# A change to a kernel

A Trainium2 kernel in Tile. Each change is traced through the code before it is run; then its result is given, and at the end why.

## The inputs

From the reference program:

~~~python
D_MODEL = 1024
BATCH = 1
SEQ = 512
DEPTH = 2
CHUNK = 64
Q_BLOCK = 128
PLE_DIM = 256
MLA_HEADS = 4
MLA_NOPE = 64
MLA_ROPE = 32
MLA_V = 64
MLA_Q_RANK = 192
MLA_KV_RANK = 128
ROPE_THETA = 10000.0
DIFF_HEADS = 4
DIFF_QK = 64
DIFF_V = 2 * DIFF_QK
SB_HEADS = 4
SB_D = 64
REL_BUCKETS = 32
REL_MAX_DIST = 128
N_EXPERTS = 16
N_GROUPS = 4
EXPERTS_PER_GROUP = N_EXPERTS // N_GROUPS
TOP_K = 2
D_EXPERT = 512
MLA_IN = MLA_Q_RANK + MLA_KV_RANK + MLA_ROPE
DIFF_IN = 2 * DIFF_HEADS * 2 * DIFF_QK + DIFF_HEADS * DIFF_V
SB_IN = 3 * SB_HEADS * SB_D
D_IN = MLA_IN + DIFF_IN + SB_IN
D_MIX = MLA_HEADS * MLA_V + DIFF_HEADS * DIFF_V + SB_HEADS * SB_D
DEEPNORM_ALPHA = (2 * DEPTH) ** 0.25
DEEPNORM_BETA = (8 * DEPTH) ** -0.25
EPS = 1e-5
NEG_INF = -1e30
kernel_name = "hybrid_chunk_causal_mla_diff_stickbreak_moe"
~~~

The reference program's inputs, by name, type and shape:

~~~text
x: float32 [1, 512, 1024]
p: float32 [2, 1, 512, 256]
positions: int32 [1, 512]
w_in: float32 [2, 1024, 2656]
mla_q_norm: float32 [2, 192]
mla_w_uq: float32 [2, 192, 384]
mla_kv_norm: float32 [2, 128]
mla_w_ukv: float32 [2, 128, 512]
diff_lambda_q1: float32 [2, 64]
diff_lambda_k1: float32 [2, 64]
diff_lambda_q2: float32 [2, 64]
diff_lambda_k2: float32 [2, 64]
diff_subln: float32 [2, 128]
rel_bias: float32 [32, 4]
w_o: float32 [2, 1024, 1024]
ln1_g: float32 [2, 1024]
ln1_b: float32 [2, 1024]
router_w: float32 [1024, 16]
router_b: float32 [16]
w_gate: float32 [2, 16, 1024, 512]
w_up: float32 [2, 16, 1024, 512]
w_down: float32 [2, 16, 512, 1024]
ple_proj: float32 [2, 256, 1024]
ple_gate: float32 [2, 1024, 1024]
ln2_g: float32 [2, 1024]
ln2_b: float32 [2, 1024]
~~~

## The kernel

This version passes the check below. Parts that the changes do not touch are left out, as marked.

~~~python
import math
from contextlib import ExitStack
from fractions import Fraction
import concourse.bass as bass
import concourse.tile as tile
from concourse import mybir
from concourse._compat import with_exitstack
F32 = mybir.dt.float32
F32R = mybir.dt.float32r
BF = mybir.dt.bfloat16
I32 = mybir.dt.int32
U32 = mybir.dt.uint32
AF = mybir.ActivationFunctionType
OP = mybir.AluOpType
# ... lines 15 to 17 left out
L, S, D, NT = 2, 512, 1024, 4
NE, DE = 16, 512
ALPHA = (2 * L) ** 0.25
LINE = 640
CAP = 112
# ... lines 23 to 34 left out
def constants():
# ... lines 36 to 51 left out
    for x in range(LINE):
        rel = x - 511
        onehot[[b for t, b in STEPS if t is None or rel >= t][-1], x] = 1.0
# ... lines 55 to 67 left out
def tile_kernel(ctx, tc, A, out):
    nc = tc.nc
    V, SC, PE, G = nc.vector, nc.scalar, nc.tensor, nc.gpsimd
    f32 = lambda ap: ap.bitcast(F32)
    one = ctx.enter_context(tc.tile_pool(name="one", bufs=1))
    w2 = ctx.enter_context(tc.tile_pool(name="w2", bufs=5))
    w4 = ctx.enter_context(tc.tile_pool(name="w4", bufs=4))
    sm = ctx.enter_context(tc.tile_pool(name="sm", bufs=4))
    ps = ctx.enter_context(tc.tile_pool(name="ps", bufs=2, space=bass.MemoryType.PSUM))
    dr = ctx.enter_context(tc.tile_pool(name="dr", bufs=1, space=bass.MemoryType.DRAM))
    FLEX = (10, 13)
    MRING = [(4, 6), (14, 15), (5, 7)]
    TEMP = 11
    LAST = 8
    TPOS = 3
    SLOTS = [i for i in range(15) if i not in (*FLEX, TEMP, LAST)]
    RA = one.tile([128, len(SLOTS), 2048], F32R, name="RA")
    NRAW = 3
    RAW = one.tile([128, NRAW, 2048], F32, name="RAW")
    VB = one.tile([128, 4096], F32, name="VB")
    CT = one.tile([128, C_KEEP], F32, name="CT")
    IDB = one.tile([128, 128], BF, name="IDB")
    STB = one.tile([128, 128], BF, name="STB")
    CHB = one.tile([128, 64], BF, name="CHB")
    IOB = one.tile([128, 128], BF, name="IOB")
    TRB = one.tile([128, 128], BF, name="TRB")
    ONB = one.tile([128, 128], BF, name="ONB")
# ... lines 95 to 100 stand in the diff
    lnp = ctx.enter_context(tc.tile_pool(name="lnp", bufs=1))
    RW = one.tile([128, 8, 32], F32R, name="RW")
    RB = one.tile([128, 16], F32, name="RB")
    ID = CT[:, C_ID:C_ID + 128]
    col = lambda k: CT[:, k:k + 1]
    bias_d = dr.tile([4, 128, 1280], F32, name="bias_d")
    row_d = dr.tile([4, LINE], F32, name="row_d")
    line_d = dr.tile([4, 128, LINE], F32, name="line_d")
    tab_d = dr.tile([3, 16, 512], F32, name="tab_d")
# ... lines 110 to 116 stand in the diff
    def trp():
        return ps.tile([128, 4, 128], F32, tag="tr", name="trp")
    def after(later, earlier, wait=mybir.DependencyClass.NoSync):
        for e in earlier:
            tc.add_manual_dep(later.ins, e.ins.name, mybir.DependencyInfo(wait, mybir.DependencyReason.DATA),
                              reason="order")
    def hint(label):
        E = mybir.EngineType
        tc.mark_branch_hint_location(label, "LikelyTaken", engines=[E.PE, E.DVE, E.Activation, E.Pool, E.SP])
    def R(slot, off, n, k=None):
        ap = (RA[:, SLOTS.index(slot)] if slot in SLOTS else state[f"slot{slot}"])[:, off:off + n]
        return ap.rearrange("p (k n) -> p k n", k=k) if k else ap
    def bc(src, n):
        return bass.AP(tensor=src.tensor, offset=src.offset, ap=[[0, 128], [1, n]])
    def column(src, n):
        return bass.AP(tensor=src.tensor, offset=src.offset, ap=[[1, n], [1, 1]])
    k512 = lambda t: t.rearrange("p (k c) -> p k c", c=512)
    k256 = lambda t: t.rearrange("p (k c) -> p k c", c=256)
    tsl = lambda t: slice(t * 128, (t + 1) * 128)
    def take(name, dtype, tag="LN"):
        state[name] = lnp.tile([128, 2048], dtype, name=name, tag=tag)
    state = {"ring": [0, 1, 2], "hold": [], "first": [], "copies": []}
    take("LN", F32)
    def raw_chunk(pieces, n):
        i = state["ring"].pop(0)
        state["ring"].append(i)
        t = (RAW[:, i] if i < NRAW else state[f"raw{i}"])[:, :n]
        for view, src in pieces:
            d = nc.sync.dma_start(view(t), src)
            state["last_load"] = d
            if state["hold"]:
                after(d, state["hold"], mybir.DependencyClass.Sync)
        return t
    def split(src, hi, lo, scale=None):
        if scale is None:
            return [SC.copy(hi, src), V.tensor_sub(lo, src, f32(hi))]
        return [SC.activation(hi, src, AF.Copy, scale=scale),
                V.scalar_tensor_tensor(lo, src, scale, f32(hi), op0=OP.mult, op1=OP.subtract)]
    def convert(raw, pair, n):
        hi, lo = R(pair[0], 0, n), R(pair[1], 0, n)
        for a in range(0, n, 1024):
            b = min(n, a + 1024)
            after(SC.copy(hi[:, a:b], raw[:, a:b]), state["copies"])
            after(V.tensor_sub(lo[:, a:b], raw[:, a:b], f32(hi[:, a:b])), state["first"])
        return hi, lo
    def chunk512(src, pair):
        hi, lo = convert(raw_chunk([(k512, src)], 2048), pair, 2048)
        return k512(hi), k512(lo)
    def mm3(o, sh, sl, mh, ml, start, stop):
        PE.matmul(o, sh, mh, start=start, stop=False)
        PE.matmul(o, sh, ml, start=False, stop=False)
        return PE.matmul(o, sl, mh, start=False, stop=stop)
    HS = (0, 1, 2, 3)
    def hT(part, k):
        return R(HS[2 * part + k // 4], (k % 4) * 512, 512)
    def rows_to_T(row, t, tags=("tr", "tr")):
        subs, his = [], []
        for g in range(2):
            p = acc(tags[g]).rearrange("p (j n) -> p j n", j=4)
            for j in range(4):
                PE.transpose(p[:, j], row[:, tsl(4 * g + j)], ID)
            hi, lo = [R(HS[2 * i + g], 0, 2048, 4)[:, :, tsl(t)] for i in range(2)]
            done = split(p, hi, lo)
            subs.append(done[1])
            his.append(done[0])
        return subs, his
    def base(t, a=0, b=1024):
        return VB[:, t * 1024 + a:t * 1024 + b]
    VD = VB[:, :2048].rearrange("p (t n) -> p t n", t=4)
    VS = VB[:, 2048:3072].rearrange("p (t n) -> p t n", t=4)
    VM = RAW[:, 2, 1024:].rearrange("p (t n) -> p t n", t=4)
    SC.dma_start(CT, A["consts"][:, :C_KEEP])
    masks = w4.tile([128, C_ALL - C_KEEP], F32, name="masks", tag="w4")
    SC.dma_start(masks, A["consts"][:, C_KEEP:])
    pos = A["positions"]
    place = lambda t: base((t + 2) % NT)
    loads = []
    for t in range(NT):
        if t == 1:
            first_raw = raw_chunk([(k256, A["w_in"][0].rearrange("(k p) c -> p k c", p=128)[:, :, 2400:2656])], 2048)
            loads.append(state["last_load"])
        d = nc.sync.dma_start(place(t), A["x"][0, tsl(t), :])
        after(d, loads[-1:] if t else [])
# ... lines 200 to 210 left out
    W_IN = [A["w_in"][l].rearrange("(k p) c -> p k c", p=128) for l in range(L)]
    def first_chunks(l):
        raw = first_raw if l == 0 else raw_chunk([(k256, W_IN[l][:, :, 2400:2656])], 2048)
        hi, lo = convert(raw, (5, 7), 2048)
        return k256(hi), k256(lo)
    def value_chunks(l):
        return [chunk512(W_IN[l][:, 4 * i:4 * i + 4, 1376:1888], ((4, 6), (5, 7))[i]) for i in range(2)]
    def layer_params(l):
        q = G if l == 0 else nc.sync
# ... lines 220 to 226 left out
        lv = w2.tile([128, 4, 64], F32, name="lv", tag="w2")
# ... lines 228 to 231 left out
        V.tensor_reduce(le, lv[:, 0:4:2], axis=AX.X, op=OP.add)
        return gq, le
    first = first_chunks(0)
    MAGIC = 1.5 * 2.0 ** 23
    def nearest(o, x, unit):
        V.tensor_scalar(o, x, MAGIC * unit, None, op0=OP.add)
        V.tensor_scalar(o, o, -MAGIC * unit, None, op0=OP.add)
    def axpy(o, x, s, y):
        V.scalar_tensor_tensor(o, x, s, y, op0=OP.mult, op1=OP.add)
    def rotary_tables():
        p64 = w2.tile([128, 64], I32, name="p64", tag="w2")
        G.dma_start(p64, bass.AP(tensor=pos.tensor, offset=pos.offset, ap=[[0, 16], [64, 8], [1, 64]]))
        ag = w4.tile([128, 10, 64], F32, name="ag", tag="w4")
        ang, t0, d1, d2, r0, hh, mm_, ll, kk = (ag[:, i] for i in range(9))
        V.tensor_copy(ang, p64)
        V.tensor_scalar(ang, ang, col(K_INV), None, op0=OP.mult)
# ... lines 248 to 260 left out
        V.tensor_scalar(ll, d1, c1[2], None, op0=OP.mult)
# ... lines 262 to 276 left out
        SC.activation(cos_t, cos_t, AF.Sin, scale=-1.0, bias=halfpi)
        V.tensor_scalar(neg_t, sin_t, -1.0, None, op0=OP.mult)
        for i, t in enumerate((cos_t, neg_t, sin_t)):
            G.dma_start(tab_d[i].rearrange("f (c n) -> (f c) n", c=8), t)
    def router_weights():
        rwr = w2.tile([128, 8, 16], F32, name="rwr", tag="w2")
        G.dma_start(rwr, A["router_w"].rearrange("(k p) e -> p k e", p=128))
        split(rwr, RW[:, :, :16], RW[:, :, 16:])
        G.dma_start(RB, bc(A["router_b"], 16))
    def bias_lines():
        relb = sm.tile([32, 4], F32, name="relb", bufs=1)
        G.dma_start(relb, A["rel_bias"])
        oneh = w4.tile([32, LINE], F32, name="oneh", tag="w4")
        G.dma_start(oneh, A["onehot"])
        ln = w4.tile([4, LINE], F32, name="ln", tag="w4")
        for a, b in ((0, 512), (512, LINE)):
            p = acc()
            PE.matmul(p[:4, :b - a], relb, oneh[:, a:b], start=True, stop=True)
# ... lines 295 to 299 left out
    def position_flag():
        prow = w2.tile([1, 512], I32, name="prow", tag="w2")
        G.dma_start(prow, bass.AP(tensor=pos.tensor, offset=pos.offset, ap=[[512, 1], [1, 512]]))
        it = w2.tile([1, 512], I32, name="it", tag="w2")
        G.iota(it, pattern=[[-1, 512]], base=0, channel_multiplier=0)
        after(V.tensor_tensor(it, it, prow, op=OP.add), state["first"])
        V.tensor_tensor(it, it, prow[:, 0:1].to_broadcast([1, 512]), op=OP.bitwise_xor)
        df = w2.tile([1, 512], F32, name="df", tag="w2")
        V.tensor_scalar(df, it, 0.0, None, op0=OP.not_equal)
        mxd = sm.tile([1, 1], F32, name="mxd", bufs=1)
        V.tensor_reduce(mxd, df, axis=AX.X, op=OP.max)
# ... lines 311 to 313 left out
    def relative_bias(flag):
        for qb in range(4):
            n = 128 * (qb + 1)
            G.dma_start(bias_d[:, :, B_AT[qb]:B_AT[qb] + n].rearrange("h p n -> p h n"),
# ... lines 318 to 320 left out
        with tc.If(odd > 0):
            kf = state["LN"][:, :1024].rearrange("p (a n) -> p a n", a=2)
            rel = state["LN"][:, 1024:].rearrange("p (a n) -> p a n", a=2)
            made = w4.tile([128, 2, 512], F32, name="made", tag="w4")
            sums = [w4.tile([128, 2, 512], F32, name="sums4", tag="w4") for _ in range(2)]
# ... lines 326 to 339 left out
            for qb in range(4):
# ... lines 341 to 344 left out
                G.memset(made[:, 0, :n], 1.0)
                for i, (_, b) in enumerate(STEPS):
                    here, beyond = made[:, i % 2, :n], made[:, 1 - i % 2, :n]
                    if i + 1 < len(STEPS):
                        G.tensor_scalar(beyond, rel[:, 0, :n], float(STEPS[i + 1][0]), None, op0=OP.is_ge)
                        G.tensor_tensor(here, here, beyond, op=OP.subtract)
# ... lines 351 to 357 left out
    for l in range(L):
# ... lines 359 to 379 left out
        ring = [(4, 6), (5, 7)]
        def turn(ring=ring):
            ring.append(ring.pop(0))
            return ring[-1]
        def in_chunk(ranges, pair=None):
# ... lines 385 to 390 left out
            hi, lo = convert(raw_chunk(pieces, 8 * n), pair or turn(), 8 * n)
# ... lines 392 to 397 left out
        def proj_qk(q0, k0, qslot, kslot, ko, pair=None):
# ... lines 399 to 423 left out
        def to_PT(P, n, eng):
# ... lines 425 to 428 left out
            src = p.rearrange("p a b -> p (a b)")[:, :n]
# ... lines 430 to 434 left out
        def attend_sb(j, heads):
            av = acc("av")
# ... lines 437 to 456 left out
        def attend_diff(h, heads, pending=None):
# ... lines 458 to 461 left out
            if h % 2 == 0:
                LN = state["LN"]
                nc.sync.dma_start(LN[:, :1280], bias_d[h])
                bias = [LN[:, B_AT[qb]:B_AT[qb] + 128 * qb + 128] for qb in range(4)]
            else:
                bt = w2.tile([128, 512], F32, name="bt", tag="w2")
                LN = state["LN"]
# ... lines 469 to 495 left out
            on = w2.tile([128, 4, 128], F32, name="on", tag="w2")
# ... lines 497 to 518 left out
        def project_mla():
# ... lines 520 to 522 left out
            split(pa1, cq[0][0], cq[0][1], gq[:, 0:1])
            sq = w4.tile([128, 2, 512], F32, name="sq", tag="w4")
# ... lines 525 to 527 left out
            split(pa2, cq[1][0], cq[1][1], gq[:, 1:2])
            SC.activation(sq[:64, 1], pa2[:64], AF.Square)
            ROPE = RAW[:, 2, :1024].rearrange("p (a n) -> p a n", a=2)
# ... lines 531 to 534 left out
            kr = w4.tile([128, 2, 512], F32, name="kr", tag="w4")
# ... lines 536 to 539 left out
            split(kr[64:96, 0], MQK[0][2][64:96], MQK[0][3][64:96])
            for h in range(1, 4):
                G.dma_start(R(h, 1024, 1024)[64:96], R(0, 1024, 1024)[64:96])
            ckg = w2.tile([128, 512], F32, name="ckg", tag="w2")
            SC.activation(ckg, pb, AF.Copy, scale=gq[:, 2:3])
            sqk = w2.tile([128, 512], F32, name="sqk", tag="w2")
            SC.activation(sqk, pb, AF.Square)
            return ROPE, (sq, sqk, ckg)
        def latent_norm(sq, sqk, ckg):
            stp = acc("s")
            for t in range(NT):
                PE.matmul(stp[:, 4 + t:5 + t], sqk[:, tsl(t)], ONF[:, :1], start=True, stop=True)
            for t in range(NT):
                PE.matmul(stp[:, t:t + 1], sq[:, 0, tsl(t)], ONF[:, :1], start=True, stop=False)
                PE.matmul(stp[:, t:t + 1], sq[:64, 1, tsl(t)], ONF[:64, :1], start=False, stop=True)
            nv = sm.tile([128, 8], F32, name="nv", bufs=1)
            V.tensor_scalar(nv[:, :4], stp[:, :4], 1.0 / 192, EPS, op0=OP.mult, op1=OP.add)
            V.tensor_scalar(nv[:, 4:], stp[:, 4:8], 1.0 / 128, EPS, op0=OP.mult, op1=OP.add)
            nr = sm.tile([128, 8], F32, name="nr", bufs=1)
            G.tensor_tensor(nr, nv, HALF, op=OP.pow)
            V.tensor_scalar(rsq[:, 0], nr[:, :4], 96 ** -0.5, None, op0=OP.mult)
            V.tensor_scalar(rsq[:, 1], nr[:, :4], -(96 ** -0.5), None, op0=OP.mult)
            dg = w2.tile([128, 4, 128], F32, name="dg", tag="w2")
            for t in range(NT):
                V.tensor_scalar(dg[:, t], ID, nr[:, 4 + t:5 + t], None, op0=OP.mult)
            prb = acc("s")
            PE.matmul(prb, ONF, dg.rearrange("p t n -> p (t n)"), start=True, stop=True)
            V.tensor_tensor(ckg, ckg, prb, op=OP.mult)
            split(ckg, ck[0], ck[1])
        def up_mla(ROPE):
            uq, ukv = A["mla_w_uq"][l], A["mla_w_ukv"][l]
            raw = raw_chunk([(lambda t: t[:, 0:384], uq[0:128]), (lambda t: t[:64, 384:768], uq[128:192]),
                             (lambda t: t[64:, 384:768], uq[0:64]), (lambda t: t[:, 768:1280], ukv)], 1280)
            UN, UR, UKV = [], [], []
            for s_ in turn():
# ... lines 575 to 578 left out
            rq = raw[:, :768].rearrange("p (k h n) -> p k h n", k=2, h=4)
            for kt in range(2):
                split(rq[:, kt, :, 64:96], UR[0][:, kt], UR[1][:, kt])
                split(rq[:, kt, :, 0:64], UN[0][:, kt], UN[1][:, kt])
            rk = raw[:, 768:].rearrange("p (h s n) -> p s h n", s=2, h=4)
            for i in range(2):
                split(rk[:, i], UKV[0][:, i], UKV[1][:, i])
            p = acc()
            for kt in range(2):
                mm3(p, m2(UR[0][:, kt]), m2(UR[1][:, kt]), cq[kt][0], cq[kt][1], kt == 0, kt == 1)
            qs = RAW[:, 2, 1024:].rearrange("p (a n) -> p a n", a=2)
# ... lines 590 to 593 left out
            split(qs[:, 0], qr_hl[0], qr_hl[1])
            for h in range(4):
                G.dma_start(R(h, 0, 1024)[64:96], R(10, 1024, 1024)[32 * h:32 * h + 32])
            return UN, UKV
        def up_rest(UN, UKV):
            for j in range(2):
                p = acc()
# ... lines 601 to 603 left out
                for o in range(2):
                    split(p[64 * o:64 * o + 64], MQK[2 * j + o][0][:64], MQK[2 * j + o][1][:64])
            for j in range(2):
                p = acc()
                mm3(p, m2(UKV[0][:, 0, 2 * j:2 * j + 2]), m2(UKV[1][:, 0, 2 * j:2 * j + 2]), ck[0], ck[1], True, True)
                for o in range(2):
                    split(p[64 * o:64 * o + 64], MQK[2 * j + o][2][:64], MQK[2 * j + o][3][:64])
            for t in range(NT):
                p = acc()
                mm3(p[:, :256], ck[0][:, tsl(t)], ck[1][:, tsl(t)], m2(UKV[0][:, 1]), m2(UKV[1][:, 1]), True, True)
                SC.copy(VM[:, t], p[:, :256])
        def attend_mla(qb):
            n = 128 * (qb + 1)
            av = acc("av").rearrange("p (j n) -> p j n", j=4)
            for j in range(2):
                pts = []
                for o in range(2):
                    h = 2 * j + o
                    s = scores(*MQK[h], qb, rows=96)
                    PE.matmul(s[:, n - 64:n], IDB, CHB, start=False, stop=True)
# ... lines 624 to 627 left out
                    P = w2.tile([128, 512], F32, name="P", tag="w2")
                    z = sm.tile([128, 1], F32, name="z")
                    exps.append(SC.activation(P[:, :n], s[:, :n], AF.Exp, bias=nb, scale=rsq[:, 0, qb:qb + 1],
# ... lines 631 to 635 left out
                for kb in range(qb + 1):
                    for o in range(2):
                        PE.matmul(av[64 * o:64 * o + 64, j], VM[:, kb, (2 * j + o) * 64:(2 * j + o + 1) * 64],
                                  pts[o][:, tsl(kb)], start=kb == 0, stop=kb == qb)
            for j in range(2):
                split(av[:, j], MIX[j][0][:, tsl(qb)], MIX[j][1][:, tsl(qb)])
# ... lines 642 to 647 left out
        def zero_sums():
            if l > 0:
                return
            zero = w4.tile([128, 1024], F32, name="zero", tag="w4")
            G.memset(zero, 0.0)
            for i in range(L):
                for t in range(NT):
                    nc.sync.dma_start(y_d[i][tsl(t), :], zero)
# ... lines 656 to 663 left out
        state["copies"] = []
# ... lines 665 to 671 left out
        state["hold"], state["first"] = [], []
        lam = SC.activation(le, le, AF.Exp)
        after(lam, sig)
        V.scalar_tensor_tensor(nlam, le[:, 1:2], -lam_init, le[:, 0:1], op0=OP.add, op1=OP.subtract)
# ... lines 676 to 685 left out
        def w_o_chunk(ks, half, pair):
            pieces = [(lambda v, i=i: k512(v)[:, i:i + 2], w_o[:, ks[i]:ks[i] + 2, half * 512:(half + 1) * 512])
                      for i in (0, 2)]
            hi, lo = convert(raw_chunk(pieces, 2048), pair, 2048)
            return {k: (k512(hi)[:, i], k512(lo)[:, i]) for i, k in enumerate(ks)}
        def project_o(WO, half, t, ks, scale, total=None):
            p = acc()
            for k in ks:
                mm3(p, MIX[k][0][:, tsl(t)], MIX[k][1][:, tsl(t)], WO[k][0], WO[k][1], k == ks[0], k == ks[-1])
            b = base(t, 512 * half, 512 * half + 512)
            if total is None:
                V.scalar_tensor_tensor(b, b, scale, p, op0=OP.mult, op1=OP.add)
            else:
                V.tensor_tensor_reduce(b, p, b, scale=scale, scalar=0.0, op0=OP.add, op1=OP.add, accum_out=total)
# ... lines 700 to 702 left out
        todo = [(half, t) for half in range(2) for t in (3, 2, 0, 1)]
        def next_weights():
            WO.append(w_o_chunk(EARLY, len(WO), wop[len(WO)]))
        for c in ORDER:
            if c == "m":
                ROPE, stats = project_mla()
                wop.append(ring[-1])
                finish()
            elif c == "r":
                ups = up_mla(ROPE)
                latent_norm(*stats)
                wop.append(ring[-1])
            elif c == "u":
                up_rest(*ups)
            elif c == "E":
                next_weights()
                for t in (3, 2):
                    nc.sync.dma_start(base(t), h_src[tsl(t), :])
                for i in range(2):
                    half, t = todo.pop(0)
                    project_o(WO[half], half, t, EARLY, ALPHA)
            else:
                finish = attend_diff(int(c), dq[int(c)], finish if c == "2" else None)
        nc.sync.dma_start(state["LN"][:, :1024], bc(A["ln1_g"][l], 1024))
        nc.sync.dma_start(state["LN"][:, 1024:], bc(A["ln1_b"][l], 1024))
        next_weights()
        for t in (0, 1):
            nc.sync.dma_start(base(t), h_src[tsl(t), :])
# ... lines 731 to 735 left out
        for half, t in todo:
            project_o(WO[half], half, t, EARLY, ALPHA)
        WO = [w_o_chunk(LATE, half, ((4, 6), (10, 13))[half]) for half in range(2)]
        mring = MRING[:]
        prow_ = w4.tile([128, 4, 256], F32, name="prow_", tag="w4")
        nc.sync.dma_start(prow_, A["p"][l, 0].rearrange("(t p) d -> p t d", p=128))
        pT = [[R(12, 512 * (2 * i + kd), 512) for kd in range(2)] for i in range(2)]
        for kd in range(2):
            p = trp()
            for t in range(NT):
                PE.transpose(p[:, t], prow_[:, t, tsl(kd)], ID)
            split(p.rearrange("p a b -> p (a b)"), pT[0][kd], pT[1][kd], 0.5)
        wg = A["ple_gate"][l].rearrange("(k p) c -> p k c", p=128)
        wp = A["ple_proj"][l].rearrange("(k p) c -> p k c", p=128)
        def proj_weights(q):
            pr_ = w2.tile([128, 512], F32, name="pr_", tag="w2")
            nc.sync.dma_start(k256(pr_), wp[:, :, q * 256:(q + 1) * 256])
            pj = w4.tile([128, 2, 512], F32R, name="pj", tag="w4")
            split(pr_, pj[:, 0], pj[:, 1])
            return [k256(pj[:, i]) for i in range(2)]
# ... lines 756 to 761 stand in the diff
                mm3(p[:, :256], hT(0, k)[:, tsl(t)], hT(1, k)[:, tsl(t)], g0[0][:, k], g0[1][:, k], k == 0, k == 7)
            for kd in range(2):
                mm3(p[:, 256:], pT[0][kd][:, tsl(t)], pT[1][kd][:, tsl(t)], pj[0][:, kd], pj[1][:, kd],
                    kd == 0, kd == 1)
            th = w2.tile([128, 512], F32, name="th", tag="w2")
            SC.activation(th[:, :256], p[:, :256], AF.Tanh, scale=0.5)
            prod = V.scalar_tensor_tensor(th[:, :256], th[:, :256], 1.0, p[:, 256:], op0=OP.add, op1=OP.mult)
# ... lines 769 to 774 stand in the diff
        def first_norm(t):
            row = base(t)
            sums = sm.tile([128, 3], F32, name="sums")
            for half in range(2):
                project_o(WO[half], half, t, LATE, 1.0, sums[:, half:half + 1])
            nm = sm.tile([128, 1], F32, name="nm")
            V.tensor_scalar(nm, sums[:, 0:1], sums[:, 1:2], -1.0 / 1024, op0=OP.add, op1=OP.mult)
            sq = RAW[:, 2, :1024]
            squares[t] = SC.activation(sq, row, AF.Square, bias=nm, accum_out=sums[:, 2:3])
            z = w4.tile([128, 1024], F32, name="z", tag="w4")
            V.scalar_tensor_tensor(z, row, nm, LN[:, :1024], op0=OP.add, op1=OP.mult)
            ve = sm.tile([128, 1], F32, name="ve")
            V.tensor_scalar(ve, sums[:, 2:3], 1.0 / 1024, EPS, op0=OP.mult, op1=OP.add)
            rs = sm.tile([128, 1], F32, name="rs")
            pows[t] = G.tensor_tensor(rs, ve, HALF[:, 0:1], op=OP.pow)
            for i in range(2):
                c = slice(512 * i, 512 * i + 512)
                V.scalar_tensor_tensor(row[:, c], z[:, c], rs, LN[:, 1024 + c.start:1024 + c.stop],
                                       op0=OP.mult, op1=OP.add)
            nc.sync.dma_start(h1_d[l][tsl(t), :], row)
        def logits(t):
            for k in range(8):
                PE.matmul(plg[:, t, :32], hT(0, k)[:, tsl(t)], RW[:, k], start=k == 0, stop=False)
                PE.matmul(plg[:, t, :16], hT(1, k)[:, tsl(t)], RW[:, k, :16], start=False, stop=k == 7)
        plg = None
        for c in MLA_REST.split():
# ... lines 801 to 803 left out
            elif c[0] == "n":
                first_norm(t)
            elif c[0] == "t":
                subs, his = rows_to_T(base(t), t, tags=("tr", "av"))
            elif c[0] == "l":
                if plg is None:
                    plg = acc("av").rearrange("p (t e) -> p t e", t=4)
                logits(t)
        for e in exps:
            after(e, [lam])
        state["ring"] = [0, 1, 2]
        ew0 = gate_weights(0, (5, 7)), proj_weights(0)
# ... lines 816 to 821 left out
        SC.activation(sco, sco, AF.Exp, scale=-1.0)
        V.tensor_scalar(sco, sco, 1.0, None, op0=OP.add)
        V.reciprocal(sco, sco)
        sel = T4("sel")
        V.tensor_tensor(sel, sco, RB[:, None, :].to_broadcast([128, 4, 16]), op=OP.add)
        g4 = lambda ap: ap.rearrange("p t (g e) -> p (t g) e", g=4)
        pr = w2.tile([128, 16, 6], F32, name="pr6", tag="w2")
        e4 = g4(sel)
        V.tensor_tensor(pr[:, :, 0:3], e4[:, :, 0:3], e4[:, :, 1:4], op=OP.add)
        V.tensor_tensor(pr[:, :, 3:5], e4[:, :, 0:2], e4[:, :, 2:4], op=OP.add)
        V.tensor_tensor(pr[:, :, 5:6], e4[:, :, 0:1], e4[:, :, 3:4], op=OP.add)
# ... lines 833 to 835 left out
        V.tensor_reduce(fm, grs, axis=AX.X, op=OP.max)
# ... lines 837 to 840 left out
        V.tensor_reduce(fm, key, axis=AX.X, op=OP.max)
# ... lines 842 to 849 left out
        for t in range(NT):
            V.max(top[:, t], msk[:, t])
        for t in range(NT):
# ... lines 853 to 860 left out
        V.tensor_tensor(mb, oh[:, 0], oh[:, 1], op=OP.add)
        prk = acc("av")
        rkv = prk[:, :64].rearrange("p (t e) -> p t e", t=4)
        for t in range(NT):
            PE.matmul(rkv[:, t], TRB, mb[:, t], start=True, stop=t == 0)
            for u in range(t):
                PE.matmul(rkv[:, t], ONB, mb[:, u], start=False, stop=u == t - 1)
        for t in range(NT):
            PE.matmul(prk[:, 64:80], ONB, mb[:, t], start=t == 0, stop=t == 3)
# ... lines 870 to 876 left out
        V.tensor_reduce(rank, c8(tmp), axis=AX.X, op=OP.add)
        def slot_tables(j, name):
            pv = acc("av")
            ohs = w2.tile([128, 8, 128], BF, name="ohs", tag="w2")
            for i in range(8):
                made = V.tensor_scalar(ohs[:, i], IOB, float(CAP + 128 * (j - 1) if j else 0), rank[:, i:i + 1],
                                       op0=OP.add, op1=OP.is_equal)
                for m in range(2):
                    PE.matmul(pv[:, :16], ohs[:, i], c8(B)[:, i, 16 * m:16 * m + 16], start=i + m == 0, stop=i + m == 8)
            ti = sm.tile([128, 16], I32, name=f"ti{name}", bufs=1)
            V.tensor_scalar(ti, pv[:, :16], 1024.0, None, op0=OP.add)
            if j == 0:
                gate_parts(made)
            for i in range(8):
                PE.matmul(pv[:, 32:80], ohs[:, i], c8(B)[:, i, 32:], start=i == 0, stop=i == 7)
            vv = sm.tile([128, 48], F32, name="vv", bufs=1)
            SC.copy(vv, pv[:, 32:80])
            gs = sm.tile([128, 16], F32, name=f"gs{name}", bufs=1)
            V.tensor_add(gs, vv[:, :16], vv[:, 16:32])
            V.tensor_add(gs, gs, vv[:, 32:])
            return ti, gs, made
        def gate_parts(made):
            after(V.tensor_tensor(tmp, oh, sco[:, None].to_broadcast([128, 2, 4, 16]), op=OP.mult), [made])
            gate = sm.tile([128, 2, 4], F32, name="gate", bufs=1)
            g8 = gate.rearrange("p c t -> p (c t)")
            V.tensor_reduce(g8, c8(tmp), axis=AX.X, op=OP.add)
            den = sm.tile([128, 4], F32, name="den", bufs=1)
            V.tensor_add(den, gate[:, 0], gate[:, 1])
            V.reciprocal(den, den)
            V.tensor_tensor(gate, gate, den[:, None].to_broadcast([128, 2, 4]), op=OP.mult)
            for i in range(3):
                gb = sm.tile([128, 8], BF, name="gb", bufs=2)
                V.tensor_copy(gb, g8)
                if i < 2:
                    V.tensor_sub(g8, g8, gb)
# ... lines 912 to 919 stand in the diff
        V.tensor_copy(cmi, cmx)
        def gather(dst, idx):
            G.indirect_dma_start(out=dst, out_offset=None, in_=h1_d[l],
                                 in_offset=bass.IndirectOffsetOnAxis(ap=idx.bitcast(U32), axis=0),
                                 bounds_check=S - 1, oob_is_err=False)
        def scatter(src, idx, dst):
            G.indirect_dma_start(out=dst, out_offset=bass.IndirectOffsetOnAxis(ap=idx.bitcast(U32), axis=0),
                                 in_=src, in_offset=None, bounds_check=S - 1, oob_is_err=False, compute_op=OP.add)
# ... lines 928 to 937 stand in the diff
                for jj in range(4):
# ... lines 939 to 956 stand in the diff
                    if between and k == BETWEEN:
                        between([made])
            return p
        def overflow():
            most = nc.values_load(cmi[0:1, 0:1], min_val=0, max_val=S)
            with tc.If(most > CAP, label=f"over{l}"):
                for j in range(1, 5):
# ... lines 964 to 974 stand in the diff
                        for i in range(2):
                            ix = sm.tile([128, 1], I32, name=f"ix{i}")
                            nc.sync.dma_start(ix, ov_d[l][i, j, bass.ds(e, 1), :].rearrange("e s -> s e"))
                            idx.append(ix)
                        xg = w4.tile([128, 1024], F32, name="xg", tag="w4")
                        G.memset(xg, 0.0)
                        gather(xg, idx[0])
                        xt = w4.tile([128, 8, 128], F32, name="xt", tag="w4")
                        for g in range(2):
                            p = trp()
                            for jj in range(4):
                                PE.transpose(p[:, jj], xg[:, tsl(4 * g + jj)], ID)
                            SC.copy(xt[:, 4 * g:4 * g + 4], p)
                        pgu = []
                        for w in (wgt, wup):
                            p = acc("s")
                            for i in range(2):
                                nc.sync.dma_start(
                                    W, w[bass.ds(e, 1), :, 4 * i:4 * i + 4].rearrange("e p k c -> (e p) k c"))
                                for k in range(4):
                                    PE.matmul(p, xt[:, 4 * i + k], W[:, k], start=i + k == 0, stop=i + k == 4)
                            pgu.append(p)
                        sg = w2.tile([128, 512], F32, name="sg", tag="w2")
                        SC.activation(sg, pgu[0], AF.Silu)
                        V.tensor_tensor(sg, sg, pgu[1], op=OP.mult)
                        p = trp()
                        for kd in range(4):
                            PE.transpose(p[:, kd], sg[:, tsl(kd)], ID)
                        ht = w2.tile([128, 4, 128], F32, name="ht", tag="w2")
                        SC.copy(ht, p)
                        yt = w4.tile([128, 1024], F32, name="yt", tag="w4")
                        for half in range(2):
                            c = slice(half * 512, half * 512 + 512)
                            nc.sync.dma_start(W, wdn[bass.ds(e, 1), :, :, c].rearrange("e p k c -> (e p) k c"))
                            p = acc("s")
# ... lines 1010 to 1018 stand in the diff
            state["ring"].append(NRAW + i)
# ... lines 1020 to 1032 stand in the diff
            def turn_hidden(earlier):
                for i in range(2):
                    x = w2.tile([128, 512], F32R, name=f"ht{i}", tag="w2")[:, :4 * CAP]
                    turned.append(x.rearrange("p (k n) -> p k n", k=4))
                p = trp()
                for kd in range(4):
                    after(PE.transpose(p[:, kd, :CAP], sg[:, tsl(kd)], ID[:CAP, :CAP]), earlier)
                return split(p[:, :, :CAP], *turned)
            def ln2_weights():
                take("LN", F32)
# ... lines 1043 to 1049 stand in the diff
                    mm3(p, turned[0][:, kd], turned[1][:, kd], hi[:, kd], lo[:, kd], kd == 0, kd == 3)
                return p
# ... lines 1052 to 1073 stand in the diff
                    q = EMBEDS[e]
                    weights = gate_weights(q, turn(mring)), proj_weights(q)
# ... lines 1076 to 1082 stand in the diff
                for half in range(2):
                    p = down(half, acc("s")[:CAP])
# ... lines 1085 to 1091 stand in the diff
        LN = state["LN"]
        chain = {}
        def norm_sums(t):
# ... lines 1095 to 1103 stand in the diff
            chain["m", t] = V.tensor_scalar(nm, sums[:, 0:1], sums[:, 1:2], -1.0 / 1024, op0=OP.add, op1=OP.mult)
            SC.activation(base(t), row, AF.Square, bias=nm, accum_out=sums[:, 2:3])
            return row, sums, nm
        def norm_scale(t, row, sums, nm):
            chain["z", t] = V.scalar_tensor_tensor(row, row, nm, LN[:, :1024], op0=OP.add, op1=OP.mult)
            ve = sm.tile([128, 1], F32, name="ve")
            chain["v", t] = V.tensor_scalar(ve, sums[:, 2:3], 1.0 / 1024, EPS, op0=OP.mult, op1=OP.add)
            rs = sm.tile([128, 1], F32, name="rs")
            chain["p", t] = G.tensor_tensor(rs, ve, HALF[:, 0:1], op=OP.pow)
            return rs
        def norm_out(t, row, rs):
            if t in ON_POOL:
                for i in range(2):
                    c = slice(512 * i, 512 * i + 512)
                    SC.activation(row[:, c], row[:, c], AF.Copy, scale=rs)
                    G.tensor_tensor(row[:, c], row[:, c], LN[:, 1024 + c.start:1024 + c.stop], op=OP.add)
            else:
                chain["f", t] = V.scalar_tensor_tensor(row, row, rs, LN[:, 1024:], op0=OP.mult, op1=OP.add)
            if l + 1 < L:
                nc.sync.dma_start(h2_d[l][tsl(t), :], row)
                rows_to_T(row, t)
            else:
# ... lines 1126 to 1135 stand in the diff
                norm_out(t - 1, *at[t - 1])
        norm_out(NT - 1, *at[NT - 1])
        order = [("x", 0, 0), ("x", 0, 1), ("m", 0), ("x", 1, 0), ("x", 1, 1), ("m", 1), ("z", 0), ("v", 0),
                 ("x", 2, 0), ("x", 2, 1), ("m", 2), ("z", 1), ("v", 1), ("f", 0), ("x", 3, 0), ("x", 3, 1), ("m", 3),
                 ("z", 2), ("v", 2), ("f", 1), ("z", 3), ("v", 3), ("f", 2), ("f", 3)]
        order = [a for a in order if a in chain]
        for a, b in zip(order, order[1:]):
            after(chain[b], [chain[a]])
        state["first"] = [chain["f", 3]]
        state["hold"] = y_in
_INS = ['x', 'p', 'positions', 'w_in', 'mla_q_norm', 'mla_w_uq', 'mla_kv_norm', 'mla_w_ukv',
        'diff_lambda_q1', 'diff_lambda_k1', 'diff_lambda_q2', 'diff_lambda_k2', 'diff_subln',
        'rel_bias', 'w_o', 'ln1_g', 'ln1_b', 'router_w', 'router_b', 'w_gate', 'w_up', 'w_down',
        'ple_proj', 'ple_gate', 'ln2_g', 'ln2_b']
def kernel(**inputs):
# ... lines 1151 to 1160 left out
    res = nc.dram_tensor("out_0_dram", (1, S, D), F32, kind="ExternalOutput").ap()
# ... lines 1162 to 1165 left out
~~~

## The check

Each version is built for the chip and then run in the instruction-level simulator with its race detector on. The run must end, and the outputs must be finite and agree with the reference within bounds. A version can fail by a data race, a semaphore race, a deadlock, NaN or inf, wrong values, a read of memory that it has not written, or a refusal by the build. The simulator fills memory that was never written with NaN and refuses most reads of bytes that still belong to an earlier tile. Tile gives a tile its slot at its first write; tiles of one tag take their slots in the order in which the code first writes them, while other ready work may be reordered; a deadlock over slots is found when the kernel is built.

## Change 1, to the kernel above

~~~diff
--- before.py
+++ after.py
@@ -95,6 +95,7 @@
     ONF = one.tile([128, 128], F32, name="ONF")
     MLA_FIRST = (3, 2)
     MLA_REST = "a1 a0 n3 n2 n1 t3 l3 n0 t2 l2 t1 l1 t0 l0"
+    FETCHED = (("u", 0, 0), ("u", 0, 1), ("d", 0, 0))
     LAST_RING = [(14, 12), (5, 7), (0, 2), (1, 3), (4, 6)]
     ON_POOL = (0,)
     HALF = one.tile([128, 8], F32, name="HALF")
@@ -110,7 +111,6 @@
     h1_d = [dr.tile([S, D], F32, name=f"h1_{i}") for i in range(L)]
     h2_d = [dr.tile([S, D], F32, name=f"h2_{i}") for i in range(L)]
     ov_d = [dr.tile([2, 4, NE, 128], I32, name=f"ov_{i}") for i in range(L)]
-    over_d = dr.tile([S, D], F32, name="over_d")
     y_d = [dr.tile([S, D], F32, name=f"y_{i}") for i in range(L)]
     def acc(tag="mm"):
         return ps.tile([128, 512], F32, tag=tag, name=tag)
@@ -756,6 +756,12 @@
         def gate_weights(q, pair):
             src = wg[:, :, q * 256:(q + 1) * 256]
             return [k256(x) for x in convert(raw_chunk([(k256, src)], 2048), pair, 2048)]
+        scaled = set()
+        def scale_columns(q):
+            scaled.add(q)
+            for t in range(NT):
+                b = base(t, 256 * q, 256 * q + 256)
+                SC.activation(b, b, AF.Copy, scale=ALPHA)
         def embed(q, t, g0, pj):
             p = acc("s" if q or t < 2 else "mm")
             for k in range(8):
@@ -769,6 +775,8 @@
             if q == 0 and t >= 2:
                 after(prod, [ohs_made])
             b = base(t, 256 * q, 256 * q + 256)
+            if q in scaled:
+                return V.tensor_tensor(b, b, th[:, :256], op=OP.add)
             V.scalar_tensor_tensor(b, b, ALPHA, th[:, :256], op0=OP.mult, op1=OP.add)
         pows, squares = {}, {}
         LN = state["LN"]
@@ -912,8 +920,6 @@
                 V.tensor_tensor(c8(B)[:, :, 32 + 16 * i:48 + 16 * i], c8(oh),
                                 gb[:, :, None].to_broadcast([128, 8, 16]), op=OP.mult)
         ti, gs, ohs_made = slot_tables(0, "")
-        for t in range(NT):
-            embed(0, t, *ew0)
         cmx = sm.tile([128, 1], F32, name="cmx", bufs=1)
         V.tensor_reduce(cmx, prk[:, 64:80], axis=AX.X, op=OP.max)
         cmi = sm.tile([128, 1], I32, name="cmi", bufs=1)
@@ -928,10 +934,12 @@
         wgt = A["w_gate"][l].rearrange("e (k p) c -> e p k c", p=128)
         wup = A["w_up"][l].rearrange("e (k p) c -> e p k c", p=128)
         wdn = A["w_down"][l].rearrange("e (k p) c -> e p k c", p=128)
-        def load_tokens(e):
+        def fetch_tokens(e):
             xg = w4.tile([128, 1024], F32, name="xg", tag="w4")[:CAP]
             G.memset(xg, 0.0)
             gather(xg, ti[:CAP, e:e + 1])
+            return xg
+        def turn_tokens(e, xg):
             xh, xl = [R(8 + e % 2, o, 8 * CAP, 8) for o in (0, 1024)]
             for g in range(2):
                 p = trp()
@@ -939,18 +947,26 @@
                     PE.transpose(p[:, jj, :CAP], xg[:, tsl(4 * g + jj)], ID[:CAP, :CAP])
                 split(p[:, :, :CAP], xh[:, 4 * g:4 * g + 4], xl[:, 4 * g:4 * g + 4])
             return xh, xl
+        fetched = {}
+        def fetch_chunk(w, e, i):
+            src = wdn[e, :, :, i * 512:(i + 1) * 512] if w == "d" else {"g": wgt, "u": wup}[w][e, :, 4 * i:4 * i + 4]
+            return raw_chunk([(k512, src)], 2048)
         def expert_chunk(w, e, i):
-            src = wdn[e, :, :, i * 512:(i + 1) * 512] if w == "d" else {"g": wgt, "u": wup}[w][e, :, 4 * i:4 * i + 4]
-            return chunk512(src, turn(mring))
-        def first_matmul(w, e, xs, between=None):
+            if (w, e, i) == ("g", 0, 0):
+                state["first"], state["copies"] = [pows[0]], [squares[0]]
+            elif (w, e, i) == ("g", 0, 1):
+                state["first"], state["copies"] = [pows[0]], [his[-1]]
+            elif (w, e, i) == ("u", 0, 1):
+                state["first"] = [ohs_made]
+            raw = fetched.pop((w, e, i), None)
+            hi, lo = convert(fetch_chunk(w, e, i) if raw is None else raw, turn(mring), 2048)
+            if e == 0:
+                state["first"], state["copies"] = [], []
+            return k512(hi), k512(lo)
+        def first_matmul(w, e, xs, between=None, chunks=None):
             p = acc(("mm", "av")[e % 2])[:CAP]
             for i in range(2):
-                if (e, w) == (0, "g"):
-                    state["first"], state["copies"] = [pows[0]], [his[-1] if i else squares[0]]
-                if (e, w, i) == (0, "u", 1):
-                    state["first"] = [ohs_made]
-                hi, lo = expert_chunk(w, e, i)
-                state["first"], state["copies"] = [], []
+                hi, lo = chunks[i] if chunks else expert_chunk(w, e, i)
                 for kk_ in range(4):
                     k = 4 * i + kk_
                     made = mm3(p, xs[0][:, k], xs[1][:, k], hi[:, kk_], lo[:, kk_], k == 0, k == 7)
@@ -964,11 +980,8 @@
                     to, go, _ = slot_tables(j, "o")
                     nc.sync.dma_start(ov_d[l][0, j - 1].rearrange("e s -> s e"), to)
                     nc.sync.dma_start(ov_d[l][1, j - 1].rearrange("e s -> s e"), go.bitcast(I32))
-                zero = w4.tile([128, 1024], F32, name="zero", tag="w4")
-                G.memset(zero, 0.0)
-                for t in range(NT):
-                    nc.sync.dma_start(over_d[tsl(t), :], zero)
-                W = RAW[:, state["ring"][0]].rearrange("p (k c) -> p k c", k=4)
+                i = state["ring"][0]
+                W = (RAW[:, i] if i < NRAW else state[f"raw{i}"]).rearrange("p (k c) -> p k c", k=4)
                 with tc.For_i(0, NE, 1) as e:
                     for j in range(4):
                         idx = []
@@ -1010,9 +1023,7 @@
                             for kd in range(4):
                                 PE.matmul(p, ht[:, kd], W[:, kd], start=kd == 0, stop=kd == 3)
                             V.tensor_scalar(yt[:, c], p, idx[1].bitcast(F32), None, op0=OP.mult)
-                        scatter(yt, idx[0], over_d)
-                for t in range(NT):
-                    G.dma_start(base(t), over_d[tsl(t), :], accum_op=OP.add)
+                        scatter(yt, idx[0], y_d[l])
         take("slot15", F32R)
         for i, slot in enumerate(FLEX):
             take(f"raw{NRAW + i}", F32, str(slot))
@@ -1020,13 +1031,21 @@
         take(f"raw{NRAW + len(FLEX)}", F32, str(TEMP))
         state["ring"].insert(TPOS, NRAW + len(FLEX))
         BETWEEN = 3
-        EMBEDS = {2: 1, 6: 2, 10: 3}
-        xs = load_tokens(0)
-        pg = first_matmul("g", 0, xs)
+        more = l + 1 < L
+        EMBEDS = {2: 1, 6: 2} if more else {2: 1, 6: 2, 10: 3}
+        chunks = [expert_chunk("g", 0, i) for i in range(2)]
+        xg = fetch_tokens(0)
+        for c in FETCHED:
+            fetched[c] = fetch_chunk(*c)
+        for t in range(NT):
+            embed(0, t, *ew0)
+        overflow()
+        xs = turn_tokens(0, xg)
+        pg = first_matmul("g", 0, xs, chunks=chunks)
         for e in range(NE):
             sg = w2.tile([128, 512], F32, name="sg", tag="w2")[:CAP]
             SC.activation(sg, pg, AF.Silu)
-            xn = load_tokens(e + 1) if e + 1 < NE else None
+            xn = turn_tokens(e + 1, fetch_tokens(e + 1)) if e + 1 < NE else None
             pu = first_matmul("u", e, xs)
             V.tensor_tensor(sg, sg, pu, op=OP.mult)
             turned = []
@@ -1043,7 +1062,6 @@
                 for i, nme in enumerate(("ln2_g", "ln2_b")):
                     d = nc.sync.dma_start(state["LN"][:, 1024 * i:1024 * i + 1024], bc(A[nme][l], 1024))
                     after(d, [state["last_load"]])
-                    after(d, [y_in[2]], mybir.DependencyClass.Sync)
             def down(half, p):
                 hi, lo = expert_chunk("d", e, half)
                 for kd in range(4):
@@ -1052,22 +1070,26 @@
             def weigh(p, half):
                 SC.activation(yt[:, half * 512:(half + 1) * 512], p, AF.Copy, scale=gs[:CAP, e:e + 1])
             if e + 1 == NE:
-                take("last", F32, str(LAST))
-                pick, yt = state["last"][:, :512], state["last"][:CAP, 512:1536]
+                y_in = [G.dma_start(base(t), y_d[l][tsl(t), :], accum_op=OP.add) for t in range(NT)]
+                take("last", F32R, str(LAST))
+                pick = w2.tile([128, 512], F32R, name="pick", tag="w2")
+                yh, yl = state["last"][:CAP, :1024], state["last"][:CAP, 1024:]
                 for t in range(NT):
                     V.tensor_scalar(pick[:, tsl(t)], CT[:, C_IOTA:C_IOTA + 128], float(128 * t), tok,
                                     op0=OP.add, op1=OP.is_equal)
+                if more:
+                    ew3 = gate_weights(3, turn(mring)), proj_weights(3)
+                    embed(3, 0, *ew3)
                 cut = turn_hidden([])
                 for half in range(2):
+                    c = slice(512 * half, 512 * half + 512)
                     p = down(half, acc("mm")[:CAP])
-                    state["first"], state["copies"] = cut[1:], cut[:1]
-                    weigh(p, half)
+                    split(p, yh[:, c], yl[:, c], gs[:CAP, e:e + 1])
+                state["first"], state["copies"] = cut[1:], cut[:1]
                 state["ring"] = [i for i in state["ring"] if i < NRAW]
-                if l + 1 < L:
+                if more:
                     first = first_chunks(l + 1)
                 state["first"], state["copies"] = [], []
-                overflow()
-                y_in = [G.dma_start(base(t), y_d[l][tsl(t), :], accum_op=OP.add) for t in range(NT)]
                 ln2_weights()
             else:
                 if e in EMBEDS:
@@ -1076,7 +1098,16 @@
                     for t in range(NT):
                         embed(q, t, *weights)
                 if e == max(EMBEDS):
-                    mring[:] = LAST_RING
+                    if more:
+                        scale_columns(3)
+                    else:
+                        mring[:] = LAST_RING
+                if more and e + 3 == NE:
+                    i, slot = NRAW, FLEX[0]
+                    state["ring"].remove(i)
+                    take(f"slot{slot}", F32R, str(slot))
+                    at_ = [15 in pair for pair in mring].index(True)
+                    mring[at_] = (14, slot)
                 pg = first_matmul("g", e + 1, xn, turn_hidden)
                 xs = xn
                 yt = w4.tile([128, 1024], F32, name="yt", tag="w4")[:CAP]
@@ -1085,7 +1116,7 @@
                     weigh(p, half)
                 scatter(yt, ti[:CAP, e:e + 1], y_d[l])
             if e == NE - 2:
-                if l + 1 < L:
+                if more:
                     params = layer_params(l + 1)
                 tok = sm.tile([128, 1], F32, name="tok", bufs=1)
                 V.tensor_copy(tok, ti[:, NE - 1:])
@@ -1095,9 +1126,10 @@
             row = w4.tile([128, 1024], F32, name="row", tag="w4")
             sums = sm.tile([128, 3], F32, name="sums")
             for i in range(2):
-                p = acc(("s", "av")[i])
+                p = acc("av")
                 c = slice(512 * i, 512 * i + 512)
-                PE.matmul(p, pick[:CAP, tsl(t)], yt[:, c], start=True, stop=True)
+                PE.matmul(p, pick[:CAP, tsl(t)], yh[:, c], start=True, stop=False)
+                PE.matmul(p, pick[:CAP, tsl(t)], yl[:, c], start=False, stop=True)
                 chain["x", t, i] = V.tensor_tensor_reduce(row[:, c], p, base(t)[:, c], scale=1.0, scalar=0.0,
                                                           op0=OP.add, op1=OP.add, accum_out=sums[:, i:i + 1])
             nm = sm.tile([128, 1], F32, name="nm")
@@ -1126,10 +1158,14 @@
                 nc.sync.dma_start(out[0, tsl(t), :], row)
         at = {}
         for t in range(2):
+            if more and t:
+                embed(3, t, *ew3)
             at[t] = norm_sums(t)
         for t in range(NT):
             rs = norm_scale(t, *at[t])
             if t + 2 < NT:
+                if more:
+                    embed(3, t + 2, *ew3)
                 at[t + 2] = norm_sums(t + 2)
             at[t] = at[t][0], rs
             if t:
~~~

### Trace

**1. Hunks.**
- `FETCHED` names three chunks for early load.
- `over_d` goes, so overflow scatters into `y_d[l]`.
- `scale_columns(q)` multiplies 256 columns of every `base(t)` by ALPHA; `embed` then only adds.
- `embed(0, …)` moves after the first `g` conversions.
- `load_tokens` splits into `fetch_tokens` (tag w4, Pool) and `turn_tokens` (slots 8 and 9, PSUM tag tr).
- `expert_chunk` takes over the `first`/`copies` edges.
- `overflow()` moves ahead of expert 0, and `W` may be `raw{i}`.
- With `more`, part 3 of the embedding moves into expert 15's pass and past it, the ring stays off `LAST_RING`, and slot 10 replaces slot 15 at e=13.
- `y_in` comes earlier; `pick` becomes an F32R w2 tile and the last expert's output a hi/lo pair in tag "8". `norm_sums` uses tag av alone.

**2. Raw ring at the start.** `state["ring"] = [0, 1, 2]`, then `gate_weights(0, (5, 7))` takes raw 0, leaving [1,2,0]. FLEX appends 3 and 4, and raw 5 goes in at `TPOS` 3, giving [1,2,0,5,3,4]. Chunk g00 takes raw 1 and g01 raw 2; the fetched u00, u01, d00 take 0, 5, 3. Is one reused before its conversion? Next pops are g(1,0) on raw 4 and g(1,1) on raw 1; d00 is then popped from `fetched`, and d01 takes raw 2. None collides.

**3. `W` in overflow.** After the fetches `ring[0]` is 4, so `W` is `state["raw4"]`, F32 [128,2048], tag "13". A bare `RAW[:, 4]` would exceed NRAW=3; the new conditional closes that. Every `PE.matmul` there reads `W` after a full load of it. Its first write now lies inside the If. If the branch is skipped, the later reader follows g(1,0)'s own 2048-column load, so nothing unwritten is read. The earlier tag "13" holder was late WO half 1, read only in `first_norm`, earlier in the code.

**4. Slots while overflow runs.** The w4 pool has four buffers. `xg` of expert 0 is held across the If, since `turn_tokens(0, xg)` follows. Inside, `xg`, `xt`, `yt` make four; `pj` of `ew0` ended with `embed(0, 3)`. The slots come from a free pool, so the next inner `xg` takes one released inside. PSUM tag s holds the two `pgu` tiles, released by Silu and the multiply before the down product; `pg` is not yet allocated.

**5. Overflow sums.** Can the scatter lose or double anything? `y_d[l]` is zeroed in `zero_sums`, and the scatters and `y_in` name the same DRAM tile, so Tile orders them. The Trainium skill's DMA page warns that an accumulate beside another access of the same bytes loses writes unless a completion semaphore separates them; Tile's dependency on `y_d[l]` supplies that. Overflow adds once, and `y_in` then carries it to `base(t)`. The removed `over_d` had its reader removed too.

**6. Moved `embed(0)`.** It reads gate weights in (5,7). Layer turns of `mring` start A=(4,6), B=(14,15), C=(5,7). g00 takes A and g01 takes B; u00 takes C, but is converted in `first_matmul("u", 0, …)`, after the four embeds. The fetches only fill raw buffers. Edges to `ohs_made` point back to an instruction already written.

**7. Pair holding `ew3`.** Could `first_chunks(l + 1)`, which writes (5,7), destroy weights that `embed(3, 1..3)` still read? Two turns precede the loop; each expert before 15 uses six (u,u,g,g,d,d) and e=2 and e=6 one more each: 2+90+2=94. Expert 15's u takes indices 94 and 95, `ew3` 96, and the downs 97 and 98. 96 mod 3 is 0, hence (4,6). The downs take B and C, and `first_chunks` follows the second down. `ew3` survives.

**8. Slot exchange at e=13.** Before u(13) the index is 2+78+2=82: u uses B (14,15) then C. The remap then runs; g(14) takes A and `(14, 10)`. `ring.remove(3)` stops new loads into tag "10", whose earlier loads are already converted in code order. `R` finds 10 absent from `SLOTS` and reads `state["slot10"]`, set by `take`. Slot 15 is last used by u(13,0), so tag LN frees for `ln2_weights`. How the next layer retakes slots lies in lines left out.

**9. Part 3 values.** At e=6 `scale_columns(3)` multiplies columns 768:1024. `y_in` adds y, then `embed` adds `th`: ALPHA·h + y + th, the same sum. `scaled` is rebuilt per layer; in layer 1 `EMBEDS` keeps q=3 at e=10 and the old path. Each `embed(3, t)` precedes `norm_sums(t)`, which reads and then overwrites `base(t)`.

**10. hT and pT lifetime.** Layer 0 now never sets `LAST_RING`, so slots 0 to 3 and 12 remain. `rows_to_T` in `norm_out` first runs at t=1, after `embed(3, 3)`. The transposed rows of the layer are all read by then.

**11. w2 and w4 at the end.** w2 holds `sg`, `pick`, then `pr_`, later `th`, then `ht0` and `ht1`: `sg`, `pick`, `ht0`, `ht1` plus one transient fit in five. w4 holds `pj` and rows 0, 1, 2: four. Row 3 needs a release while row 0 still awaits `norm_out(0)`. `embed(3, 3)` comes before `norm_sums(3)` and frees `pj`, without a row of its own. That fits exactly, and no `chain` edge puts an embed behind row 3.

**12. New operands.** `split(p, yh, yl, gs…)` gives the Vector engine a PSUM source and an SBUF `hi`: one PSUM tensor input, as the Trainium skill's PSUM page requires. `pick` holds 0 and 1, exact in F32R; `yh` and `yl` are F32R on 112 partitions, so both matmul operands match. Each product is 512 fp32 columns, one bank. The pair starts True/False and ends False/True. Tag "8" was last read as expert 14's tokens; expert 15's are in slot 9.

**13. Removed wait.** The Sync edge from `y_in[2]` to the ln2 loads goes. Those loads write LN only, and Tile orders them by slot 15's release, so no data relied on the edge. `y_in` is assigned before `state["hold"] = y_in`. `cut` is set before its use for `first_chunks`.

**14. Weighing.** No step ends in a fault. The tightest places are the w4 count with `pj`, closed by `embed(3, t + 2, *ew3)` preceding `norm_sums(t + 2)`, and the riskiest new access is the late read of `ew3`, closed by `ew3 = gate_weights(3, turn(mring))` landing on (4,6). Remaining doubt is a slot deadlock around the If, whose raw4 first write is new. The forecast is a pass.

Verdict before the run: it passes the check (chance of passing: 82 in 100).

### Result

The version deadlocked.

~~~text
DeadlockException: Deadlock detected!
Tile xg_4683 (needed by I-4494, BassTileConditionalBlock from kernel.py::978) is waiting for a slot of tag 'w4' of pool 'w4' (bufs=4); only 1 of that tag's slots is held (by xg_4332), but this control-flow block can't start until as many are free as its body uses.
If the tiles on a line above must be live at the same time, raise bufs= for their tag or give some of them another tag.
  line 1198, in kernel: with tile.TileContext(nc) as tc:
~~~

## Trying a fix

The message says that a control-flow block cannot start: its body needs w4 slots for tiles such as xg_4683, and one of the four is held by xg_4332. `xg = fetch_tokens(0)` precedes `overflow()`, and its readers in `turn_tokens(0, xg)` follow it, so that tile lives across the If. Inside, four unrolled `j` passes create `xg`, `xt` and `yt`, twelve w4 tiles, which can occupy all four slots. The block starts as one unit and likely wants four free; three are. It waits for the tokens' release, while their readers stand behind it. Step 4's count of one plus three misses this. With the block's body as it is and `bufs=4`, a repair must leave no w4 tile live across the block. Moving only the fetch does so, and keeps the early weight loads and early overflow.

~~~diff
--- before.py
+++ after.py
@@ -1035,5 +1035,4 @@
         EMBEDS = {2: 1, 6: 2} if more else {2: 1, 6: 2, 10: 3}
         chunks = [expert_chunk("g", 0, i) for i in range(2)]
-        xg = fetch_tokens(0)
         for c in FETCHED:
             fetched[c] = fetch_chunk(*c)
@@ -1041,4 +1040,5 @@
             embed(0, t, *ew0)
         overflow()
+        xg = fetch_tokens(0)
         xs = turn_tokens(0, xg)
         pg = first_matmul("g", 0, xs, chunks=chunks)
~~~

Expert 0's tokens now take their slot after the block, and `pj` of `ew0` ends with the four embeds before it, so w4 can be empty when the block starts. No printed w2 or PSUM tile is held across it either. The values do not change. Remaining risks are the first write of `raw4` inside the If, and the tight w4 count around `ew3` and the final rows, which the build may not have reached. A pass is more likely than not. Chance of passing: 77 in 100.

The patched version passed the check.

The run confirms that the build orders every instruction and the check passes once no token tile spans the block; the patched version was not run on a chip. The patch cures the fault for the check. It gives up the chance to fetch expert 0's tokens before the overflow block. Another tag for that tile, as the message suggests, could keep the early fetch.

## Why change 1 failed

The rule that decides the case is in the message: a control-flow block "can't start until as many are free as its body uses". A tile written before the block and read after it takes one slot away for the whole block. With three of four free the block still waits, so it evidently wants all four. In the passing kernel, `load_tokens` fetched and turned its tokens together, and `overflow()` ran after the last expert, so no token tile spanned it.

On a chip. The build stops while the instructions are being ordered, so no program exists and nothing reaches a chip.

The trace in hindsight. Step 4 went wrong. It saw that `xg` of expert 0 "is held across the If" and then let "the next inner `xg`" take "one released inside". That assumed the block takes slots one at a time, like straight-line code, and no line was cited for it. A conditional block is scheduled as a discrete unit. Setting `for j in range(4)`, with its three w4 tiles a trip, beside `bufs=4` and the place of `turn_tokens(0, xg)` after `overflow()` would have raised the question of what the block needs free at its start.

Step 14 did suspect a slot deadlock around the If, but tied it to raw4's first write. The message does not mention that write, and the patched version keeps it inside the If and passes. The recounts of steps 7 and 8 hold: 94 turns before expert 15, `ew3` on (4,6), and 82 before u(13).

To carry over. When a control-flow block, such as an `If`, stands between a tile's write and its last read, whichever of them the change moved, and the body's own tiles of that tag are all first written inside it, count that tile as held and require the tag to have free, at the block's start, as many slots as the whole body uses (at most `bufs`), not only the peak of one trip.
